# A change to a kernel

A Trainium2 kernel in raw Bass. Each change is traced through the code before it is run; then its result is given, and at the end why.

## The inputs

From the reference program:

~~~python
D_MODEL = 2048
BATCH = 1
SEQ = 256
DEPTH = 1
GMLP_CHUNK = 128
GMLP_GROUPS = 4
GMLP_GROUP_DIM = 128
GMLP_WIDTH = GMLP_GROUPS * GMLP_GROUP_DIM
DN_HEADS = 8
DN_HEAD_DIM = 128
DN_WIDTH = DN_HEADS * DN_HEAD_DIM
DN_CONV = 4
DN_CHUNK = 64
XA_HEADS = 4
XA_HEAD_DIM = 128
XA_WIDTH = XA_HEADS * XA_HEAD_DIM
N_MEM = 256
MIX_WIDTH = GMLP_WIDTH + DN_WIDTH + XA_WIDTH
EPS = 1e-6
SEG_WIDTHS = (GMLP_WIDTH, GMLP_WIDTH, GMLP_WIDTH,
              DN_WIDTH, DN_WIDTH, DN_WIDTH, DN_WIDTH, DN_HEADS, DN_HEADS,
              XA_WIDTH, XA_WIDTH)
IN_WIDTH = sum(SEG_WIDTHS)
SPLIT_POINTS = tuple(sum(SEG_WIDTHS[:i + 1]) for i in range(len(SEG_WIDTHS) - 1))
CHUNK = 64
Q_BLOCK = 2 * CHUNK
HEAD_DIM = 128
SB_HEADS = 8
FOX_HEADS = 8
SB_WIDTH = SB_HEADS * HEAD_DIM
FOX_WIDTH = FOX_HEADS * HEAD_DIM
IN_SPLITS = [SB_WIDTH, SB_WIDTH, SB_WIDTH,
             FOX_WIDTH, FOX_WIDTH, FOX_WIDTH,
             FOX_HEADS,
             D_MODEL, D_MODEL]
PEER_HEADS = 8
def setup_inputs(seed=0):
    out = dict(first_inputs(seed))
    for name, value in second_inputs(seed + 1).items():
        if name != "x":
            out[name + "_2"] = value
    return out
def setup_inputs(seed=0):
    import zlib
    import numpy as np
    out = dict(_drawn_inputs(seed))
    spreads = {}
    factors = {'mem_norm_g': 4.917,
     'norm_mix_gain_2': 2.681,
     'norm_final_gain_2': 7.358,
     'norm_ffn_gain_2': 4.768}
    for name, (base, spread) in spreads.items():
        noise = np.random.default_rng([zlib.crc32(name.encode()), seed]).standard_normal(out[name].shape)
        drawn = base * np.exp(spread * noise) if base else spread * noise
        out[name] = __import__('jax').numpy.asarray(drawn.astype(out[name].dtype))
    for name, factor in factors.items():
        out[name] = (out[name] * factor).astype(out[name].dtype)
    return out
~~~

## The kernel

This version passes the check below. Parts that the changes do not touch are left out, as marked.

~~~python
import concourse.bass as bass
from concourse import mybir
from concourse.alu_op_type import AluOpType as ALU
from contextlib import ExitStack
F32 = mybir.dt.float32
F32R = mybir.dt.float32r
U32 = mybir.dt.uint32
ACT = mybir.ActivationFunctionType
AX = mybir.AxisListType.X
P = 128
D = 2048
KT = D // P
S = 256
TT = S // P
# ... lines 15 to 23 left out
LEVELS = 6
TAPS = 4
TOPK = 16
# ... lines 27 to 33 stand in the diff
U_KV = 0
U_IN = U_KV + KV_UNITS
U_OUT = U_IN + IN_UNITS
# ... lines 37 to 39 left out
U_Q = U_OUT2 + OUT_UNITS
U_EXP = U_Q + OUT_UNITS
U_END = U_EXP + EXPERT_CHUNKS * CHUNK_UNITS
# ... lines 43 to 49 stand in the diff
    import numpy as np
    a, b = np.arange(P)[:, None], np.arange(P)[None, :]
    same = (a // CHUNK) == (b // CHUNK)
# ... lines 53 to 63 left out
def first_unit(kind, e):
    return U_EXP + KT * ORDER.index((kind, e))
# ... lines 66 to 80 left out
def program(nc, ap, out, g_dram):
    ctx = ExitStack()
    with ctx:
        base = [16512]
        def at(name, shape, off, dt=F32):
            return nc.alloc_sbuf_tensor_at(name, shape, dt, offset=off)
        def take(nbytes):
            off = base[0]
            base[0] += (nbytes + 31) // 32 * 32
            assert base[0] <= 229344, base[0]
            return off
        def sem(name):
# ... lines 93 to 100 stand in the diff
        xhi = at("xhi", [P, KT, S], o_hi, F32R)
        xlo = at("xlo", [P, KT, S], o_lo, F32R)
        take(64)
        o_whi = take(16 * K)
        whi = at("whi", [P, 4, HALF, P], o_whi, F32R)
        wlo = at("wlo", [P, 4, HALF, P], take(16 * K), F32R)
        cst = at("cst", [P, NCONST, P], take(NCONST * 512))
        gains = at("gains", [P, 6, KT], take(6 * KT * 4))
# ... lines 109 to 112 left out
        rstd = at("rstd", [P, S], take(S * 4))
        o_A = base[0]
        assert all((o - o_whi) % 1024 == 1024 - 64 for o in (o_T, o_hi, o_lo, o_A))
        A = lambda k: o_A + int(k * K)
        def c(n):
            return cst[:, n, :]
        ab_bias, a_log, f_bias, eps = small[:, 16:32], small[:, 32:40], small[:, 40:48], small[:, 9:10]
        ident = c(IDENT)
# ... lines 121 to 144 left out
        red = at("red", [P, S], A(64.5))
# ... lines 146 to 169 left out
        sm = A(64.5)
# ... lines 171 to 198 left out
        fcol = at("fcol", [P, TT, 8], sm + 192)
        f8 = at("f8", [8, S], sm + 128 + K)
        ft8 = at("ft8", [8, S], sm + 128 + K)
        cf8 = at("cf8", [8, S], sm + 128 + 2 * K)
        skt = at("skt", [P, 16, P], A(48))
# ... lines 204 to 212 stand in the diff
        tl = at("tl", [P, 8, TOPK], A(60.5), U32)
# ... lines 214 to 220 stand in the diff
        gst = at("gst", [P, 2, P, 16], A(32))
        offs = (o_T, A(0), A(16))
        hidden = [at(f"hidden{n}", [P, KT, S], o) for n, o in enumerate(offs)]
# ... lines 224 to 240 stand in the diff
        hi_ready, lo_ready, pe_half = sem("hi_ready"), sem("lo_ready"), sem("pe_half")
        evac = [sem("evac0"), sem("evac1")]
        v_chain, a_chain = sem("v_chain"), sem("a_chain")
        cst_in, x_ld, tab_ld, out_st = (sem(n) for n in ("cst_in", "x_ld", "tab_ld", "out_st"))
        mem_ld = [sem(f"mem_ld{q}") for q in range(4)]
        norm_sq, norm_red, norm_sum, norm_std = (sem(n) for n in ("norm_sq", "norm_red", "norm_sum", "norm_std"))
# ... lines 247 to 249 left out
        def sg(name):
            if name not in signals:
                signals[name] = sem(name)
            return signals[name]
        def gated(e):
            up = hid_upper if e < EXPERT_CHUNKS - 2 else (xhi, xlo)[e % 2]
            return up, hid_lower[e % 3]
        GH = HEADS // 2
# ... lines 258 to 261 left out
        val = (banks[:, 6:8, :].rearrange("p b n -> p (b n)"), banks[:, 0:2, :].rearrange("p b n -> p (b n)"))
        scan_o, scan_ds, scan_ss = banks[:, 2, :], banks[:, 3:5, :].rearrange("p b n -> p (b n)"), banks[:, 5, :]
        def pq(g):
            two = banks[:, 6:8, :] if g % 2 == 0 else banks[:, 0:2, :]
            return two[:, 0, :], two[:, 1, :]
# ... lines 267 to 273 stand in the diff
                lead = i * 8 + (2 * (u0 + j) - 6)
                if not (isinstance(lead, int) and lead <= 0):
                    sp.wait_ge(lo_ready, lead)
                n = i * RING + j
                sp.dma_start(raw[:, j, :, :].rearrange("p k m -> p (k m)"),
# ... lines 279 to 284 left out
            sp.dma_start(cst[:], ap["consts"]).then_inc(cst_in, 16)
            load(ap["w_kv"], U_KV, 0, 1)
            sp.dma_start(X[:], ap["x"]).then_inc(x_ld, 16)
            sp.dma_start(cw[:], ap["conv"]).then_inc(cst_in, 16)
            sp.dma_start(wab[:], ap["w_abf"]).then_inc(cst_in, 16)
            sp.dma_start(small[:, 0:1], ap["dn_g"]).then_inc(cst_in, 16)
            sp.dma_start(small[:, 1:9], ap["gmlp_ln"]).then_inc(cst_in, 16)
            sp.dma_start(small[:, 16:48], ap["head_rows"]).then_inc(cst_in, 16)
# ... lines 293 to 298 left out
            sp.wait_ge(sg("xa_out"), 1)
            sp.dma_start(wst[:], ap["ws"]).then_inc(tab_ld, 16)
            sp.dma_start(bs_row[:], ap["bs"]).then_inc(tab_ld, 16)
# ... lines 302 to 306 left out
            stream(ap["w_br"], BR_UNITS, U_BR)
            stream(ap["w_out2"], OUT_UNITS, U_OUT2)
            sp.wait_ge(sg("merged"), KT // 2)
# ... lines 310 to 320 stand in the diff
                with pool.Fori(u0 // RING, u1 // RING) as i:
                    for j in range(RING):
                        for h in range(2):
                            s = (2 * j + h) % 4
                            pool.wait_ge(hi_ready, i * 8 + (2 * j + h + 1))
                            pool.tensor_tensor(wlo[:, s, :, :], raw[:, j, h * HALF:(h + 1) * HALF, :],
                                               whi[:, s, :, :].bitcast(F32), ALU.subtract).then_inc(lo_ready, 1)
# ... lines 328 to 333 left out
        def _(act):
            step = Chain(act, a_chain)
            def conv_unit(i, u0, d):
                j = d % RING
                act.wait_ge(raw_in[j], i * 16 + 16 * ((u0 + d) // RING + 1))
                for h in range(2):
                    lead = i * 8 + (2 * (u0 + d) + h - 3)
                    if not (isinstance(i, int) and lead <= 0):
                        act.wait_ge(pe_half, lead)
                    act.activation(whi[:, (2 * j + h) % 4, :, :], raw[:, j, h * HALF:(h + 1) * HALF, :],
                                   ACT.Copy).then_inc(hi_ready, 1)
            def segment(u0, n, body=None, first=False, after=None):
                def run(i):
                    for j in range(RING):
                        if u0 + j + 1 < U_END or not isinstance(i, int):
                            conv_unit(i, u0, j + 1)
                        if body:
                            body(i, j, u0)
                        if after and j in after:
                            after[j]()
                if after is not None:
                    assert n == RING
                    return run(0)
                if first:
                    run(0)
                with act.Fori(1 if first else 0, n // RING) as i:
                    run(i)
            def into(dst, func):
                def body(i, j, u0):
                    act.wait_ge(pe_half, i * 8 + (2 * (u0 + j) + 2))
                    act.activation(dst[:, bass.ds(i * RING + j, 1), :], unit_ps[:, j % 2:j % 2 + 1, 0:S], func
                                   ).then_inc(evac[j % 2], 1)
                return body
            def wait_units(u):
                act.wait_ge(evac[0], u // 2)
                act.wait_ge(evac[1], u // 2)
            def norm_squares(n, src, ready, dst=T16):
# ... lines 371 to 376 stand in the diff
                    act.wait_ge(evac[u % 2], (u0 + u) // 2 + 1)
                    act.activation(bhi[:, u, :], X[:, u, :], ACT.Copy, scale=gain(u)).then_inc(sg("res_hi"), 1)
                    if second is not None:
                        act.activation(sq2[:, u, :], X[:, u, :], ACT.Square, scale=second(u))
                    act.activation(T16[:, u, :], X[:, u, :], ACT.Square).then_inc(sg("res_sq"), 1)
            def rsqrt_of(dst, sums, n):
                step(act.activation(dst, sums, ACT.Ln, scale=1.0 / n, bias=eps))
                return act.activation(dst, dst, ACT.Exp, scale=-0.5)
            def norm_root(n, dst=rstd):
                act.wait_ge(norm_sum, n + 1)
                rsqrt_of(dst[:], psf[:, 0:S], D).then_inc(norm_std, 1)
            def upper_quarter(q, ready, src=T16, dst=xhi):
                act.wait_ge(*ready)
                act.activation(dst[:, 4 * q:4 * q + 4, :], src[:, 4 * q:4 * q + 4, :], ACT.Copy).then_inc(lin_hi, 1)
            def upper(ready, src=T16, dst=xhi):
# ... lines 392 to 422 left out
            for n in range(8):
                act.activation(xa_p[:, n, :], psf[:, 1024 + n * S:1024 + (n + 1) * S], ACT.Exp, bias=nx[:, n:n + 1],
                               accum_out=rs[:, n:n + 1]).then_inc(sg("xa_exp"), 1)
# ... lines 426 to 535 left out
            for g in range(2):
                act.wait_ge(sg("fx_max"), g + 1)
                for n in range(2 * GH):
                    src = za_g[g][:, n * P:(n + 1) * P] if n < GH else za_g[g][:, GH * P + (n - GH) * S:GH * P + (n - GH + 1) * S]
                    col = slice(2 * GH * g + n, 2 * GH * g + n + 1)
                    act.activation(src, src, ACT.Exp, bias=nfx[:, col], accum_out=rfx[:, col]).then_inc(sg("fx_exp"), 1)
            for g in range(2):
                act.wait_ge(sg("fx_pt_mm"), g + 1)
                act.activation(zb_g[g], at_banks[g][:, 0:SCORES], ACT.Copy).then_inc(sg("fx_pt"), 1)
# ... lines 545 to 554 left out
            def gather(g16):
                b = g16 % 2
                if g16 >= 2:
                    act.wait_ge(sg(f"gate_store{b}"), g16 // 2 * 16)
                    act.wait_ge(sg("gated_first"), g16 - 1)
                for q in range(4):
                    act.wait_ge(sg("gate_mm"), g16 * 16 + (4 * q + 4))
                    act.activation(gst[:, b, :, 4 * q:4 * q + 4].rearrange("p e t -> p t e"),
                                   ps[:, q, :].rearrange("p (t e) -> p t e", t=4), ACT.Copy).then_inc(sg("gate_out"), 1)
# ... lines 564 to 569 stand in the diff
                else:
                    act.wait_ge(sg("gated_first"), S // ONEHOTS)
                    for b in range(2):
# ... lines 573 to 611 stand in the diff
                    load_gates(EXPERT_CHUNKS - 2)
                    quarter(3, {})
                elif kind == "up":
# ... lines 615 to 618 left out
                    segment(u0 + 4, 12)
                elif e == EXPERT_CHUNKS - 3:
# ... lines 621 to 642 stand in the diff
            def gain_col(gain, k):
                return gains[:, gain, k:k + 1]
            def scale_tiles(ks, src, gain, by, dst, done):
                for k in ks:
                    ins = dve.scalar_tensor_tensor(dst[:, k, :], src[:, k, :], gain(k), by[:], ALU.mult, ALU.mult)
                    if done is not None and k % 4 == 3:
                        ins.then_inc(done, 1)
            def lower_quarter(n, q, src=T16, hi=xhi, lo=xlo):
                dve.wait_ge(lin_hi, 4 * n + q + 1)
                dve.tensor_tensor(lo[:, 4 * q:4 * q + 4, :], src[:, 4 * q:4 * q + 4, :],
                                  hi[:, 4 * q:4 * q + 4, :].bitcast(F32), ALU.subtract).then_inc((lin_lo, lin_lo2)[q // 2], 1)
# ... lines 654 to 656 left out
            def residual_tiles(n, u0, gain, two=False):
                for u in range(OUT_UNITS):
                    dve.wait_ge(pe_half, 2 * (u0 + u) + 2)
                    dve.tensor_tensor(X[:, u, :], unit_ps[:, u % 2, 0:S], X[:, u, :], ALU.add).then_inc(evac[u % 2], 1)
# ... lines 661 to 677 left out
            def segment(u0, n, body):
                with dve.Fori(0, n // RING) as i:
                    for j in range(RING):
                        dve.wait_ge(pe_half, i * 8 + (2 * (u0 + j) + 2))
                        body(i, j).then_inc(evac[j % 2], 1)
# ... lines 683 to 691 left out
            def tile_sum(dst, src, done=None):
                ins = dve.tensor_reduce(dst, src.rearrange("p k n -> p n k"), AX, ALU.add)
                step(ins) if done is None else ins.then_inc(done, 1)
# ... lines 695 to 698 left out
            def add_to_x(i, j):
                return dve.tensor_tensor(blk(X, i, j), unit_ps[:, j % 2:j % 2 + 1, 0:S], blk(X, i, j), ALU.add)
# ... lines 701 to 874 left out
            dve.scalar_tensor_tensor(rstd[:], psf[:, 512:512 + S], 1.0 / D, rstd[:], ALU.mult, ALU.add).then_inc(sg("mean_sq"), 1)
# ... lines 876 to 950 left out
            with dve.Fori(0, BR_UNITS // 2) as i:
                ga = sga[:, bass.ds(i * 2, 2), :].rearrange("p a n -> p (a n)")
                gb = sgb[:, bass.ds(i * 2, 2), :].rearrange("p a n -> p (a n)")
                dve.wait_ge(pe_half, i * 4 + (2 * U_BR + 2))
                dve.tensor_tensor(ga, unit_ps[:, 0, :], ga, ALU.mult).then_inc(evac[0], 1)
                dve.wait_ge(pe_half, i * 4 + (2 * U_BR + 4))
                dve.tensor_tensor(gb, unit_ps[:, 1, :], gb, ALU.mult).then_inc(evac[1], 1)
                dve.wait_ge(evac[1], i + (U_BR // 2 + 1))
                dve.tensor_tensor(ga, ga, gb, ALU.add).then_inc(sg("merged"), 1)
            lower(L_MERGED, sga)
            residual_tiles(1, U_OUT2, lambda k: gain_col(G_FFN, k))
            dve.wait_ge(norm_std, N_X3 + 1)
# ... lines 963 to 968 left out
            def top16(vals, idx, src):
                work = rest[:, 0:src.shape[-1]]
                step(dve.max(vals[:, 0:8], src))
                step(dve.max_index(idx[:, 0:8], vals[:, 0:8], src))
# ... lines 973 to 1006 stand in the diff
                    ins.then_inc(sg("gate_arg"), 1)
                else:
                    step(ins)
            dve.wait_ge(sg("gate_exp"), 1)
            for t in range(TT):
# ... lines 1012 to 1014 left out
                dve.tensor_tensor(g3, g3, gs[:].unsqueeze(2).broadcast_to([P, 8, TOPK]), ALU.mult).then_inc(sg("picked"), 1)
# ... lines 1016 to 1021 left out
            def onehots(g16):
                for b8 in range(0, ONEHOTS, 8):
# ... lines 1024 to 1038 stand in the diff
            onehots(0)
            for g16 in range(1, S // ONEHOTS):
                onehots(g16)
                gate_first(g16 - 1)
            gate_first(S // ONEHOTS - 1)
            def gate_quarter(e, q):
                upper, lower_ = gated(e)
                if q == 0 and e == 0:
# ... lines 1047 to 1054 stand in the diff
                    elif e:
                        dve.wait_ge(pe_half, 2 * (first_unit("down", e - 1) + KT))
                ks = slice(4 * q, 4 * q + 4)
                h = hidden[e % 3][:, ks, :]
                h4 = h.rearrange("p a (g n) -> p a g n", g=16)
# ... lines 1060 to 1095 stand in the diff
                return nc.tensor.matmul(o, lhsT, rhs, start=start, stop=stop, **k)
            beats = [0]
            def pause(k, z):
# ... lines 1099 to 1103 left out
            def unit_body(u, j, hi, lo, par, paired=False, fresh=None, between=None, paused=False):
                s0 = (2 * j) % 4
                o = unit_ps[:, j % 2, :]
                if not (isinstance(par, int) and par == 0):
                    pe.wait_ge(evac[j % 2], par)
                for h in range(2):
                    def tile(k):
                        return k + HALF * (j % 2) if paired else k + HALF * h
                    def upper_x(k):
                        if fresh is not None and k % 4 == 0:
                            pe.wait_ge(*fresh(tile(k) // 4)[0])
                    def lower_x(k):
                        if fresh is not None and k % 4 == 0:
                            pe.wait_ge(*fresh(tile(k) // 4)[1])
# ... lines 1118 to 1132 left out
                    def with_lower_w(stop):
                        pe.wait_ge(lo_ready, u * 2 + (2 * j + h + 1))
# ... lines 1135 to 1143 left out
                    z.then_inc(pe_half, 1)
                    if between is not None and h == 0:
                        between()
            def split(n):
                return lambda q: ((lin_hi, 4 * n + q + 1), ((lin_lo, lin_lo2)[q // 2], 2 * n + q % 2 + 1))
            def tiles(n):
                return lambda q: ((sg("res_hi"), KT * n + 4 * q + 4), (sg("res_lo"), KT * n + 4 * q + 4))
            def gates_of(e):
# ... lines 1152 to 1199 stand in the diff
                    z = mm(psf[:, 0:S], ones, halves[:, h, :], h == 0, h == 1)
                z.then_inc(norm_sum, 1)
            def tile_sums(reds, squares, two=False):
                pe.wait_ge(norm_red, reds)
                mm(psf[:, 0:S], ones, red[:], True, False)
                if two:
                    mm(psf[:, 512:512 + S], ones, red_sq2, True, False)
                for k in range(12, KT):
                    pe.wait_ge(*squares(k))
                    z = mm(psf[:, 0:S], ones, T16[:, k, :], False, k == KT - 1)
                    if two:
                        z = mm(psf[:, 512:512 + S], ones, sq2[:, k, :], False, k == KT - 1)
                z.then_inc(norm_sum, 1)
            def by_tile(n):
                return lambda k: (sg("res_sq"), KT * n + k + 1)
            def tr(o, i, idn=None):
                return nc.tensor.transpose(o, i, ident if idn is None else idn)
# ... lines 1217 to 1378 left out
            last = lambda h: h % 4 == 3
# ... lines 1380 to 1435 left out
            def wait_units(u):
                pe.wait_ge(evac[0], u // 2)
                pe.wait_ge(evac[1], u // 2)
# ... lines 1439 to 1500 left out
                weighted_values(g, sg("wv_mm"))
            segment(U_BR, BR_UNITS, paired=True, fresh=split(L_ATT))
            segment(U_OUT2, OUT_UNITS, fresh=split(L_MERGED))
# ... lines 1504 to 1515 stand in the diff
                for t in range(TT):
                    for a in range(3):
                        z = tr(psf[:, 2048 + (4 * t + a) * P:2048 + (4 * t + a + 1) * P], picks[:, t, a, :])
                z.then_inc(sg("picks_t"), 1)
            def gates(g16):
                for q in range(4):
                    if g16:
                        pe.wait_ge(sg("gate_out"), g16 * 4 + (q - 3))
                    if q % 2 == 0:
                        pe.wait_ge(sg("oh2"), g16 * 2 + (q // 2 + 1))
                    for b in range(4 * q, 4 * q + 4):
                        pe.wait_ge(sg("oh"), g16 * 16 + (b + 1))
# ... lines 1528 to 1553 stand in the diff
    from concourse.bass_utils import run_bass_kernel_spmd
    def units(w):
        k, n = w.shape
        return w.reshape(k // P, P, n // P, P).transpose(2, 1, 0, 3).reshape(n // P, P, k)
# ... lines 1558 to 1566 left out
    w2 = x["w_in_2"][0]
    cuts2 = np.cumsum([0] + [1024] * 6 + [8, 2048, 2048])
    qa, ka, va, qb, kb, vb, fl, ga, gb = (w2[:, cuts2[i]:cuts2[i + 1]] for i in range(9))
# ... lines 1570 to 1584 stand in the diff
        "dn_g": x["dn_norm_g"][0].reshape(P, 1),
        "gmlp_ln": np.concatenate([column(x["gmlp_ln_g"][0]), column(x["gmlp_ln_b"][0])], 1),
        "ws": x["gmlp_ws"][0].transpose(2, 0, 1),
        "bs": x["gmlp_bs"][0].reshape(1, GROUPS * P),
# ... lines 1589 to 1596 left out
        "w_exp": np.concatenate([(up if kind == "up" else down)[e] for kind, e in ORDER]),
    }
# ... lines 1599 to 1607 stand in the diff
~~~

## The check

Each version is built for the chip and then run in the instruction-level simulator with its race detector on. The run must end, and the outputs must be finite and agree with the reference within bounds. A version can fail by a data race, a semaphore race, a deadlock, NaN or inf, wrong values, a read of memory that it has not written, or a refusal by the build. The simulator fills memory that was never written with NaN and refuses most reads of bytes that still belong to an earlier tile.

## Change 1, to the kernel above

~~~diff
--- before.py
+++ after.py
@@ -27,7 +27,9 @@
 RING = 4
 HALF = KT // 2
 ONEHOTS = 16
-GATE_GROUPS = (0,) + (1, 1, 1, 2) * 3 + (1, 0, 0)
+PAIRS = TOPK + 7 * 8 + 8
+GATE_START = 7
+GATE_GROUPS = (0,) * GATE_START + (1, 1, 0) * 8 + (0,)
 KV_UNITS, IN_UNITS, OUT_UNITS, IN2_UNITS, BR_UNITS = 8, 52, KT, 80, KT // 2 * 2
 EXPERT_CHUNKS = 8
 CHUNK_UNITS = 2 * KT
@@ -43,7 +45,7 @@
 AHEAD = 3
 IDENT, ONES, TRI_LE, TRI_LT, TRI_GT, C64_LE, C64_GT, IOTA, LEVEL0 = range(9)
 NCONST = LEVEL0 + LEVELS
-G_MEM, G_LN, G_FINAL, G_MIX, G_FFN = range(5)
+G_MEM, G_LN, G_FINAL, G_MIX, G_FFN, G_OUT = range(6)
 N_MEM, N_X, N_X1, N_X3, N_OUT = range(5)
 L_MEM, L_X, L_MIXED, L_IN2, L_ATT, L_MERGED, L_EXP = range(7)
 def shape_constants():
@@ -93,8 +95,7 @@
             return ctx.enter_context(nc.semaphore(name))
         K = 1024
         raw = at("raw", [P, RING, KT, P], take(32 * K))
-        o_X = take(16 * K)
-        X = at("X", [P, KT, S], o_X)
+        X = at("X", [P, KT, S], take(16 * K))
         o_T = take(16 * K)
         T16 = at("T16", [P, KT, S], o_T)
         o_hi, o_lo = take(16 * K), take(16 * K)
@@ -204,9 +205,11 @@
         picks = at("picks", [P, TT, 3, P], A(24))
         sc = at("sc", [P, TT, 16, P], A(32))
         cand = at("cand", [P, 8, S], A(48))
+        pairs = at("pairs", [P, 8, PAIRS], A(48))
+        over = at("over", [P, 8, TOPK], A(62.125))
+        tail = at("tail", [P, 8, TOPK], A(62.625))
         v16 = at("v16", [P, 16, TOPK], A(56))
         i16 = at("i16", [P, 16, TOPK], A(57), U32)
-        if16 = at("if16", [P, 16, TOPK], A(58))
         ts = at("ts", [P, 8, TOPK], A(59))
         ti = at("ti", [P, 8, TOPK], A(59.5), U32)
         th = at("th", [P, 8, TOPK], A(60), U32)
@@ -214,7 +217,7 @@
         thf = at("thf", [P, 8, TOPK], A(61))
         tlf = at("tlf", [P, 8, TOPK], A(61.5))
         gs = at("gs", [P, 8], A(62))
-        rest = at("rest", [P, 2 * P], A(63))
+        rest = at("rest", [P, P], A(63.25))
         sel = at("sel", [P, 3, S], A(64.25))
         oh1 = at("oh1", [P, ONEHOTS, P], A(48))
         oh2 = at("oh2", [P, ONEHOTS, P], A(56))
@@ -224,17 +227,13 @@
         hid_lower = [at(f"hid_lower{n}", [P, KT, S], o, F32R) for n, o in enumerate(offs)]
         hid_upper = at("hid_upper", [P, KT, S], A(48), F32R)
         gch = at("gch", [P, 16, KT, 16], A(32))
-        Xt = at("Xt", [P, 4, TT, 4 * P], o_X)
-        gain_row = at("gain_row", [P, 4, 4 * P], A(16))
-        sq_out = at("sq_out", [P, 4, TT, 4 * P], o_T)
-        Xg = at("Xg", [P, 4, TT, 4 * P], A(32))
-        ssq = at("ssq", [P, TT, 4], sm)
-        rfin = at("rfin", [P, TT], sm + 32)
         banks = ctx.enter_context(nc.psum_tensor("banks", [P, 8, 512], F32))
         unit_ps = banks[:, 0:2, :]
         ps = banks[:, 2:8, :]
         psf = ps.rearrange("p b n -> p (b n)")
-        down_ps = lambda G, t: banks[:, 2 + 2 * (G % 2) + t, :]
+        iota_ps = banks[:, 7, 3 * P:4 * P]
+        first_ps = banks[:, 7, 2 * P:3 * P]
+        index_ps = banks[:, 7, 0:2 * P]
         ps_a = banks[:, 4:8, :].rearrange("p b n -> p (b n)")
         ps_b = banks[:, 0:4, :].rearrange("p b n -> p (b n)")
         raw_in = [sem(f"raw_in{r}") for r in range(RING)]
@@ -267,7 +266,7 @@
         block = ctx.enter_context(nc.Block())
         @block.sync
         def _(sp):
-            sp.dma_start(gains[:, 0:5, :], ap["gains"]).then_inc(sg("gains_in"), 16)
+            sp.dma_start(gains[:], ap["gains"]).then_inc(sg("gains_in"), 16)
             for q in range(4):
                 sp.dma_start(mem_in[:, 4 * q:4 * q + 4, :], ap["mem"][:, 4 * q:4 * q + 4, :]).then_inc(mem_ld[q], 16)
             def load(src, u0, i, j):
@@ -310,11 +309,6 @@
             sp.dma_start(skt[:], ap["sub_keys"]).then_inc(tab_ld, 16)
             stream(ap["w_q"], OUT_UNITS, U_Q)
             stream(ap["w_exp"], EXPERT_CHUNKS * CHUNK_UNITS, U_EXP)
-            rows_of = out.rearrange("(t p) (q n) -> q p t n", p=P, n=4 * P)
-            for q, sem_, n in ((0, sg("fin_act"), TT), (2, sg("fin_dve"), TT), (1, sg("fin_act"), 2 * TT), (3, sg("fin_dve"), 2 * TT)):
-                sp.wait_ge(sem_, n)
-                sp.dma_start(rows_of[q], Xg[:, q, :, :]).then_inc(out_st, 16)
-            sp.wait_ge(out_st, 4 * 16)
         @block.gpsimd
         def _(pool):
             def lower(u0, u1):
@@ -371,6 +365,21 @@
                 for q in range(4):
                     act.wait_ge(*ready[q])
                     act.activation(dst[:, 4 * q:4 * q + 4, :], src[:, 4 * q:4 * q + 4, :], ACT.Square).then_inc(norm_sq, 1)
+            def residual_segment(n, u0):
+                def squares(k0, n):
+                    act.activation(T16[:, k0:k0 + n, :], X[:, k0:k0 + n, :], ACT.Square).then_inc(norm_sq, 1)
+                segment(u0, 8)
+                wait_units(u0 + 4)
+                squares(0, 4)
+                segment(u0 + 8, 4)
+                wait_units(u0 + 8)
+                squares(4, 4)
+                segment(u0 + 12, 4, after={})
+                wait_units(u0 + 12)
+                squares(8, 4)
+                for k in range(12, KT):
+                    act.wait_ge(evac[k % 2], (u0 + k) // 2 + 1)
+                    squares(k, 1)
             def residual_tiles(u0, gain, second=None):
                 for u in range(OUT_UNITS):
                     conv_unit(0, u0, u + 1)
@@ -564,6 +573,11 @@
                 act.wait_ge(sg("gate_out"), g16 * 4 + 4)
                 act.dma_start(g_dram[g16],
                               gst[:, b, :, :].rearrange("p e t -> p (e t)")).then_inc(sg(f"gate_store{b}"), 16)
+            def upper_halves():
+                act.wait_ge(sg("gated_first"), S // ONEHOTS)
+                act.wait_ge(sg("gate_mm"), S)
+                for q in range(4):
+                    act.activation(hid_upper[:, 4 * q:4 * q + 4, :], hidden[0][:, 4 * q:4 * q + 4, :], ACT.Copy).then_inc(sg("hid_hi"), 1)
             def load_gates(e):
                 if e > 1:
                     act.wait_ge(sg("gates_used"), 4 * (e - 1))
@@ -573,39 +587,30 @@
                         act.wait_ge(sg(f"gate_store{b}"), 8 * 16)
                 act.dma_start(gch[:], g_dram[:, :, e * (KT * 16):(e + 1) * (KT * 16)].rearrange("g p n -> p g n")
                               ).then_inc(sg("gate_in"), 16)
+            scf = sc[:].rearrange("p t a n -> p (t a n)")
+            for n in range(8):
+                act.wait_ge(sg("key_scores"), n + 1)
+                act.activation(scf[:, n * 512:(n + 1) * 512], ps[:, n % 5, :], ACT.Copy).then_inc(sg("key_out"), 1)
             def exp_gates():
                 act.wait_ge(sg("gate_arg"), 1)
                 g3 = picks[:, :, 2, :]
                 act.activation(g3, g3, ACT.Exp).then_inc(sg("gate_exp"), 1)
-            def token_rows(q):
-                act.wait_ge(sg("xt_mm"), q + 1)
-                for t in range(TT):
-                    act.activation(Xt[:, q, t, :], down_ps(q, t), ACT.Copy).then_inc(sg("xt_out"), 1)
-            def load_gain():
-                act.wait_ge(pe_half, 2 * (first_unit("down", EXPERT_CHUNKS - 3) + KT))
-                act.dma_start(gain_row[:], ap["gain_row"]).then_inc(sg("gain_row"), 16)
-            def squares(q):
-                act.wait_ge(sg("down_out"), TT * (4 * (EXPERT_CHUNKS - 1) + q + 1))
-                for t in range(TT):
-                    act.activation(sq_out[:, q, t, :], Xt[:, q, t, :], ACT.Square, accum_out=ssq[:, t, q:q + 1]).then_inc(sg("ssq"), 1)
             for kind, e in ORDER:
                 u0 = first_unit(kind, e)
                 gelu = into(hidden[e % 3], ACT.Gelu_apprx_tanh) if kind == "up" else None
                 quarter = lambda q, after: segment(u0 + 4 * q, 4, gelu and into_at(hidden[e % 3], 4 * q), after=after)
                 into_at = lambda dst, k0: into(dst[:, k0:k0 + 4, :], ACT.Gelu_apprx_tanh)
-                if (kind, e) == ("up", 1):
-                    quarter(0, {2: lambda: token_rows(0), 3: lambda: token_rows(1)})
-                    quarter(1, {})
-                    quarter(2, {2: lambda: token_rows(2), 3: lambda: token_rows(3)})
-                    quarter(3, {3: exp_gates})
-                elif (kind, e) == ("up", 2):
-                    done = 0
+                if (kind, e) in (("up", 1), ("up", 2)):
                     for q in range(4):
                         after = {}
                         for j in range(4):
-                            n = GATE_GROUPS[4 * q + j]
-                            after[j] = lambda g0=done, n=n: [gather(g) for g in range(g0, g0 + n)]
-                            done += n
+                            n = KT * (e - 1) + 4 * q + j
+                            if n == GATE_START - 1:
+                                after[j] = exp_gates
+                            elif GATE_GROUPS[n]:
+                                after[j] = lambda g=sum(GATE_GROUPS[:n]): gather(g)
+                            elif n == 2 * KT - 1:
+                                after[j] = upper_halves
                         quarter(q, after)
                 elif (kind, e) == ("up", EXPERT_CHUNKS - 1):
                     segment(u0, 12, gelu)
@@ -621,22 +626,14 @@
                     segment(u0, 12)
                     quarter(3, {0: lambda: load_gates(EXPERT_CHUNKS - 1)})
                 elif e == EXPERT_CHUNKS - 2:
-                    segment(u0, 4)
-                    quarter(1, {1: load_gain})
-                    segment(u0 + 8, 8)
+                    segment(u0, KT)
                 else:
-                    quarter(0, {})
-                    for q in range(1, 4):
-                        quarter(q, {})
-                        squares(q - 1)
-                    squares(3)
-            act.wait_ge(sg("mean_sq"), 2)
-            rsqrt_of(rfin[:], rfin[:], D).then_inc(norm_std, 1)
-            act.wait_ge(norm_std, N_OUT + 1)
-            act.wait_ge(sg("xg"), 6)
-            for q in range(2):
-                for t in range(TT):
-                    act.activation(Xg[:, q, t, :], Xg[:, q, t, :], ACT.Copy, scale=rfin[:, t:t + 1]).then_inc(sg("fin_act"), 1)
+                    residual_segment(N_OUT, u0)
+            norm_root(N_OUT)
+            for q in range(4):
+                act.wait_ge(sg("result"), q + 1)
+                act.dma_start(out[:, 4 * q:4 * q + 4, :], T16[:, 4 * q:4 * q + 4, :]).then_inc(out_st, 16)
+            act.wait_ge(out_st, 4 * 16)
         @block.vector
         def _(dve):
             step = Chain(dve, v_chain)
@@ -973,34 +970,43 @@
                 step(dve.match_replace(work, vals[:, 0:8], src, -3.0e38))
                 step(dve.max(vals[:, 8:16], work))
                 step(dve.max_index(idx[:, 8:16], vals[:, 8:16], work))
-            scf = sc[:].rearrange("p t a n -> p (t a n)")
-            for n in range(8):
-                dve.wait_ge(sg("key_scores"), n + 1)
-                dve.tensor_copy(scf[:, n * 512:(n + 1) * 512], ps[:, n % 6, :]).then_inc(sg("key_out"), 1)
-            dve.wait_ge(sg("key_out"), 8)
             heads = lambda t: t.rearrange("p (h k) -> p h k", h=8)
             for t in range(TT):
                 for hp in range(16):
+                    if hp % 4 == 0:
+                        dve.wait_ge(sg("key_out"), 4 * t + hp // 4 + 1)
                     top16(v16[:, hp, :], i16[:, hp, :], sc[:, t, hp, :])
-                step(dve.tensor_copy(if16[:], i16[:]))
+                if t == 0:
+                    dve.wait_ge(sg("iota"), 1)
+                    dve.wait_ge(sg("key_out"), 8)
                 v4_ = v16[:].rearrange("p (h two) k -> p h two k", two=2)
-                i4_ = if16[:].rearrange("p (h two) k -> p h two k", two=2)
+                step(dve.tensor_copy(index_ps, i16[:].rearrange("p a k -> p (a k)")))
+                i4_ = index_ps.rearrange("p (h two k) -> p h two k", two=2, k=TOPK)
+                first, second = first_ps.rearrange("p (h k) -> p h k", h=8), v4_[:, :, 1, :]
+                step(dve.tensor_copy(first, v4_[:, :, 0, :]))
+                dve.tensor_tensor(pairs[:, :, 0:TOPK], first[:, :, 0:1].broadcast_to([P, 8, TOPK]), second, ALU.add)
+                dve.tensor_tensor(pairs[:, :, TOPK:PAIRS - 8].rearrange("p h (i j) -> p h i j", j=8),
+                                  first[:, :, 1:8].unsqueeze(3).broadcast_to([P, 8, 7, 8]),
+                                  second[:, :, 0:8].unsqueeze(2).broadcast_to([P, 8, 7, 8]), ALU.add)
+                step(dve.tensor_tensor(pairs[:, :, PAIRS - 8:PAIRS], first[:, :, 8:TOPK], second[:, :, 0:1].broadcast_to([P, 8, 8]), ALU.add))
                 for h in range(8):
-                    step(dve.tensor_tensor(cand[:, h, :].rearrange("p (i j) -> p i j", i=TOPK),
-                                           v4_[:, h, 0, :].unsqueeze(2).broadcast_to([P, TOPK, TOPK]),
-                                           v4_[:, h, 1, :].unsqueeze(1).broadcast_to([P, TOPK, TOPK]), ALU.add))
-                for h in range(8):
-                    top16(ts[:, h, :], ti[:, h, :], cand[:, h, :])
-                step(dve.tensor_scalar(th[:], ti[:], 4, None, ALU.logical_shift_right))
-                step(dve.tensor_scalar(tl[:], ti[:], 15, None, ALU.bitwise_and))
+                    top16(ts[:, h, :], ti[:, h, :], pairs[:, h, :])
+                step(dve.tensor_scalar(th[:], ti[:], 3, None, ALU.logical_shift_right))
+                step(dve.tensor_scalar(tl[:], ti[:], 7, None, ALU.bitwise_and))
                 step(dve.tensor_copy(thf[:], th[:]))
                 step(dve.tensor_copy(tlf[:], tl[:]))
-                iota16 = cst[:, IOTA, 0:TOPK].unsqueeze(1).broadcast_to([P, P, TOPK])
+                step(dve.scalar_tensor_tensor(over[:], thf[:], float(PAIRS // 8 - 1), tlf[:], ALU.is_equal, ALU.mult))
+                step(dve.tensor_scalar(tail[:], thf[:], 1.0, 8.0, ALU.is_equal, ALU.mult))
+                step(dve.tensor_scalar(thf[:], thf[:], -1.0, 0.0, ALU.add, ALU.max))
+                step(dve.tensor_tensor(tlf[:], tlf[:], over[:], ALU.subtract))
+                step(dve.tensor_tensor(thf[:], thf[:], over[:], ALU.add))
+                step(dve.tensor_tensor(tlf[:], tlf[:], tail[:], ALU.add))
+                iota16 = iota_ps[:, 0:TOPK].unsqueeze(1).broadcast_to([P, P, TOPK])
                 c3 = cand[:].rearrange("p h (k j) -> p (h k) j", j=TOPK)
                 c4 = cand[:].rearrange("p h (k j) -> p h k j", j=TOPK)
                 for half, pos in enumerate((thf, tlf)):
                     step(dve.tensor_tensor(c3, iota16, pos[:].rearrange("p h k -> p (h k)").unsqueeze(2).broadcast_to([P, P, TOPK]), ALU.is_equal))
-                    step(dve.tensor_tensor(c4, c4, i4_[:, :, half, :].unsqueeze(2).broadcast_to([P, 8, TOPK, TOPK]), ALU.mult))
+                    step(dve.tensor_tensor(c4, i4_[:, :, half, :].unsqueeze(2).broadcast_to([P, 8, TOPK, TOPK]), c4, ALU.mult))
                     step(dve.tensor_reduce(picks[:, t, half, :], c3, AX, ALU.add))
                 ins = dve.tensor_tensor(heads(picks[:, t, 2, :]), ts[:], ts[:, :, 0:1].broadcast_to([P, 8, TOPK]), ALU.subtract)
                 if t == TT - 1:
@@ -1024,15 +1030,16 @@
                     if g16:
                         dve.wait_ge(sg("gate_mm"), g16 * ONEHOTS + (b8 + 8 - ONEHOTS))
                     row = sel[:, 1, g16 * ONEHOTS + b8:g16 * ONEHOTS + b8 + 8]
-                    dve.tensor_tensor(oh2[:, b8:b8 + 8, :], c(IOTA).unsqueeze(1).broadcast_to([P, 8, P]),
+                    dve.tensor_tensor(oh2[:, b8:b8 + 8, :], iota_ps.unsqueeze(1).broadcast_to([P, 8, P]),
                                       row.unsqueeze(2).broadcast_to([P, 8, P]), ALU.is_equal).then_inc(sg("oh2"), 1)
                     for b in range(b8, b8 + 8):
                         col = lambda a: sel[:, a, g16 * ONEHOTS + b:g16 * ONEHOTS + b + 1]
-                        dve.tensor_scalar(oh1[:, b, :], c(IOTA), col(0), col(2), ALU.is_equal, ALU.mult).then_inc(sg("oh"), 1)
+                        dve.tensor_scalar(oh1[:, b, :], iota_ps, col(0), col(2), ALU.is_equal, ALU.mult).then_inc(sg("oh"), 1)
             def gate_first(g16):
                 if g16 == 0:
-                    dve.wait_ge(evac[0], (U_EXP + KT) // 2)
-                    dve.wait_ge(evac[1], (U_EXP + KT) // 2)
+                    u = first_unit("up", 0)
+                    dve.wait_ge(evac[0], (u + KT) // 2)
+                    dve.wait_ge(evac[1], (u + KT) // 2)
                 dve.wait_ge(sg("gate_out"), g16 * 4 + 4)
                 h = hidden[0][:, :, g16 * ONEHOTS:(g16 + 1) * ONEHOTS]
                 dve.tensor_tensor(h, h, gst[:, g16 % 2, 0:KT, :], ALU.mult).then_inc(sg("gated_first"), 1)
@@ -1047,8 +1054,9 @@
                     dve.wait_ge(sg("gated_first"), S // ONEHOTS)
                     dve.wait_ge(sg("gate_mm"), S)
                 elif q == 0:
-                    dve.wait_ge(evac[0], (U_EXP + KT * (e + 1)) // 2)
-                    dve.wait_ge(evac[1], (U_EXP + KT * (e + 1)) // 2)
+                    u = first_unit("up", e)
+                    dve.wait_ge(evac[0], (u + KT) // 2)
+                    dve.wait_ge(evac[1], (u + KT) // 2)
                     dve.wait_ge(sg("gate_in"), 16 * e)
                     if e >= EXPERT_CHUNKS - 2:
                         dve.wait_ge(pe_half, 2 * (first_unit("up", EXPERT_CHUNKS - 1) + KT))
@@ -1060,36 +1068,33 @@
                 if e:
                     dve.tensor_tensor(h4, h4, gch[:, :, ks, :].rearrange("p g a n -> p a g n"), ALU.mult).then_inc(sg("gates_used"), 1)
                     dve.wait_ge(sg("gates_used"), 4 * (e - 1) + q + 1)
-                step(dve.tensor_copy(upper[:, ks, :], h))
+                if e:
+                    step(dve.tensor_copy(upper[:, ks, :], h))
+                else:
+                    dve.wait_ge(sg("hid_hi"), q + 1)
                 dve.tensor_tensor(lower_[:, ks, :], h, upper[:, ks, :].bitcast(F32), ALU.subtract).then_inc(sg("hid_lo"), 1)
-            def add_group(e, q):
-                dve.wait_ge(pe_half, 2 * (first_unit("down", e) + 4 * q + 4))
-                for t in range(TT):
-                    dve.tensor_tensor(Xt[:, q, t, :], down_ps(4 * e + q, t), Xt[:, q, t, :], ALU.add).then_inc(sg("down_out"), 1)
-            dve.wait_ge(sg("xt_out"), 4 * TT)
             for e in range(EXPERT_CHUNKS):
+                u0 = first_unit("down", e)
                 if e < EXPERT_CHUNKS - 2:
                     for q in range(4):
                         gate_quarter(e, q)
-                for q in range(4):
-                    if EXPERT_CHUNKS - 3 <= e < EXPERT_CHUNKS - 1:
+                if e < EXPERT_CHUNKS - 3:
+                    segment(u0, KT, add_to_x)
+                elif e == EXPERT_CHUNKS - 1:
+                    for k in range(KT):
+                        dve.wait_ge(pe_half, 2 * (u0 + k) + 2)
+                        dve.tensor_tensor(X[:, k, :], unit_ps[:, k % 2, 0:S], X[:, k, :], ALU.add).then_inc(evac[k % 2], 1)
+                        if k == 13:
+                            dve.wait_ge(norm_sq, 8 + 3)
+                            tile_sum(red[:], T16[:, 0:12, :], norm_red)
+                else:
+                    for q in range(4):
                         gate_quarter(e + 1, q)
-                    add_group(e, q)
-                    if e == EXPERT_CHUNKS - 1 and q < 3:
-                        if q == 0:
-                            dve.wait_ge(sg("gain_row"), 16)
-                        dve.wait_ge(sg("down_out"), TT * (4 * e + q + 1))
-                        for t in range(TT):
-                            dve.tensor_tensor(Xg[:, q, t, :], Xt[:, q, t, :], gain_row[:, q, :], ALU.mult).then_inc(sg("xg"), 1)
-            dve.wait_ge(sg("ssq"), 4 * TT)
-            dve.tensor_reduce(rfin[:], ssq[:], AX, ALU.add).then_inc(sg("mean_sq"), 1)
+                        for j in range(4):
+                            dve.wait_ge(pe_half, 2 * (u0 + 4 * q + j) + 2)
+                            add_to_x(q, j).then_inc(evac[j % 2], 1)
             dve.wait_ge(norm_std, N_OUT + 1)
-            dve.wait_ge(sg("xg"), 6)
-            for t in range(TT):
-                dve.tensor_scalar(Xg[:, 2, t, :], Xg[:, 2, t, :], rfin[:, t:t + 1], None, ALU.mult).then_inc(sg("fin_dve"), 1)
-            for t in range(TT):
-                dve.scalar_tensor_tensor(Xg[:, 3, t, :], Xt[:, 3, t, :], rfin[:, t:t + 1], gain_row[:, 3, :], ALU.mult, ALU.mult
-                                         ).then_inc(sg("fin_dve"), 1)
+            scale_tiles(range(KT), X, lambda k: gain_col(G_OUT, k), rstd, T16, sg("result"))
         @block.tensor
         def _(pe):
             def mm(o, lhsT, rhs, start=True, stop=True, **k):
@@ -1152,48 +1157,12 @@
                 return lambda q: ((sg("hid_lo"), 4 * e + q + 1),) * 2
             def unit(u, hi=xhi, lo=xlo, fresh=None, between=None):
                 unit_body(u - u % 2, u % 2, hi, lo, u // 2, False, fresh, between)
-            def segment(u0, n, paired=False, hi=xhi, lo=xlo, fresh=None, between=None, par=None):
-                par = u0 // 2 if par is None else par
+            def segment(u0, n, paired=False, hi=xhi, lo=xlo, fresh=None, between=None):
                 for j in range(2):
-                    unit_body(u0, j, hi, lo, par, paired, fresh if j == 0 or paired else None, between if j == 0 else None, j == 1)
+                    unit_body(u0, j, hi, lo, u0 // 2, paired, fresh if j == 0 or paired else None, between if j == 0 else None, j == 1)
                 with pe.Fori(1, n // 2) as i:
                     for j in range(2):
-                        unit_body(i * 2 + u0, j, hi, lo, i + par, paired)
-            def token_rows(q):
-                if q == 0:
-                    pe.wait_ge(sg("key_out"), 8)
-                if q >= 2:
-                    pe.wait_ge(sg("xt_out"), TT * (q - 1))
-                for t in range(TT):
-                    for n in range(4):
-                        z = tr(down_ps(q, t)[:, n * P:(n + 1) * P], X[:, 4 * q + n, t * P:(t + 1) * P])
-                z.then_inc(sg("xt_mm"), 1)
-            def down(e):
-                hi, lo = gated(e)
-                u0 = first_unit("down", e)
-                for g in range(4):
-                    G = 4 * e + g
-                    if G >= 2:
-                        pe.wait_ge(sg("down_out"), TT * (G - 1))
-                    for kq in range(4):
-                        u = u0 + 4 * g + kq
-                        if g == 0:
-                            pe.wait_ge(sg("hid_lo"), 4 * e + kq + 1)
-                        for h in range(2):
-                            s = (2 * u + h) % 4
-                            wh, wl = (w[:, s, :, :].rearrange("p k m -> p (k m)") for w in (whi, wlo))
-                            def products(x, w, last=False):
-                                for k in range(2):
-                                    for t in range(TT):
-                                        z = mm(down_ps(G, t), x[:, 4 * kq + 2 * h + k, t * P:(t + 1) * P], w[:, k * 4 * P:(k + 1) * 4 * P],
-                                               start=w is wh and x is hi and kq == 0 and h == 0 and k == 0,
-                                               stop=last and kq == 3 and h == 1 and k == 1)
-                                return z
-                            pe.wait_ge(hi_ready, 2 * u + h + 1)
-                            products(hi, wh)
-                            products(lo, wh)
-                            pe.wait_ge(lo_ready, 2 * u + h + 1)
-                            products(hi, wl, True).then_inc(pe_half, 1)
+                        unit_body(i * 2 + u0, j, hi, lo, i + u0 // 2, paired)
             def norm_sums(n, halves):
                 for h in range(2):
                     pe.wait_ge(norm_red, 2 * n + h + 1)
@@ -1504,12 +1473,13 @@
             segment(U_Q, OUT_UNITS, False, bhi, blo, tiles(1), lambda: tile_sums(7, by_tile(1)))
             wait_units(U_EXP)
             pe.wait_ge(tab_ld, 48)
+            mm(iota_ps, ident, c(IOTA)).then_inc(sg("iota"), 1)
             for n in range(8):
-                if n >= 6:
-                    pe.wait_ge(sg("key_out"), n - 5)
+                if n >= 5:
+                    pe.wait_ge(sg("key_out"), n - 4)
                 for b in range(4):
                     t, hp = n // 4, 4 * (n % 4) + b
-                    z = mm(ps[:, n % 6, b * P:(b + 1) * P], T16[:, hp, t * P:(t + 1) * P], skt[:, hp, :])
+                    z = mm(ps[:, n % 5, b * P:(b + 1) * P], T16[:, hp, t * P:(t + 1) * P], skt[:, hp, :])
                 z.then_inc(sg("key_scores"), 1)
             def transpose_picks():
                 pe.wait_ge(sg("picked"), TT)
@@ -1528,26 +1498,21 @@
                         mm(ps[:, q, (b % 4) * P:(b % 4 + 1) * P], oh2[:, b, :], oh1[:, b, :]).then_inc(sg("gate_mm"), 1)
             for kind, e in ORDER:
                 u0 = first_unit(kind, e)
-                if (kind, e) == ("up", 2):
-                    g16 = 0
-                    for n, groups in enumerate(GATE_GROUPS):
-                        unit_body(u0 + n - n % 2, n % 2, xhi, xlo, (U_EXP + 2 * KT + n) // 2)
-                        if n == 0:
+                if (kind, e) in (("up", 1), ("up", 2)):
+                    for n in range(KT):
+                        unit_body(u0 + n - n % 2, n % 2, xhi, xlo, (u0 + n) // 2)
+                        m = KT * (e - 1) + n
+                        if m == GATE_START - 1:
                             transpose_picks()
-                        for _ in range(groups):
-                            gates(g16)
-                            g16 += 1
-                elif (kind, e) == ("up", 1):
-                    token_rows(0)
-                    token_rows(1)
-                    segment(u0, 8, par=(U_EXP + KT) // 2)
-                    token_rows(2)
-                    token_rows(3)
-                    segment(u0 + 8, 8, par=(U_EXP + KT) // 2 + 4)
+                        if GATE_GROUPS[m]:
+                            gates(sum(GATE_GROUPS[:m]))
                 elif kind == "up":
-                    segment(u0, KT, fresh=split(L_EXP) if e == 0 else None, par=(U_EXP + KT * e) // 2)
+                    segment(u0, KT, fresh=split(L_EXP) if e == 0 else None)
+                elif e < EXPERT_CHUNKS - 1:
+                    segment(u0, KT, False, *gated(e), gates_of(e))
                 else:
-                    down(e)
+                    segment(u0, KT, False, *gated(e), gates_of(e))
+                    tile_sums(8, lambda k: (norm_sq, 8 + 3 + (k - 11)))
 def kernel(**inputs):
     import numpy as np
     import concourse.bacc as bacc
@@ -1570,15 +1535,14 @@
     br = np.stack([x["w_branch_a_2"][0], x["w_branch_b_2"][0]])
     br = br.reshape(2, KT // 2, P, KT // 2, 2, P).transpose(3, 0, 2, 4, 1, 5).reshape(BR_UNITS, P, D)
     up = units(x["expert_u_2"][0].T).reshape(EXPERT_CHUNKS, KT, P, D)
-    down = x["expert_v_2"][0].reshape(EXPERT_CHUNKS, 4, 4, P, 4, 4 * P).transpose(0, 4, 1, 3, 2, 5).reshape(EXPERT_CHUNKS, KT, P, D)
+    down = x["expert_v_2"][0].reshape(EXPERT_CHUNKS, KT, P, KT, P).transpose(0, 3, 2, 1, 4).reshape(EXPERT_CHUNKS, KT, P, D)
     small = np.stack([x["dn_dt_bias"][0], np.zeros(8, np.float32), x["dn_a_log"][0], x["b_forget_2"][0]])
     arrays = {
         "mem": features(x["mem"][0]),
         "x": features(x["x"][0]),
         "consts": shape_constants(),
         "gains": np.stack([column(x[n].reshape(-1)) for n in
-                           ("mem_norm_g", "ln_g", "final_g", "norm_mix_gain_2", "norm_ffn_gain_2")], 1),
-        "gain_row": np.broadcast_to(x["norm_final_gain_2"].reshape(1, 4, 4 * P), (P, 4, 4 * P)),
+                           ("mem_norm_g", "ln_g", "final_g", "norm_mix_gain_2", "norm_ffn_gain_2", "norm_final_gain_2")], 1),
         "conv": x["conv_w"][0].reshape(TAPS, 24, P).transpose(2, 1, 0),
         "w_abf": np.concatenate([da, db, fl], 1).reshape(KT, P, 24).transpose(1, 0, 2),
         "head_rows": np.broadcast_to(small.reshape(1, 32), (P, 32)),
@@ -1599,9 +1563,9 @@
     arrays = {k: np.ascontiguousarray(v) for k, v in arrays.items()}
     nc = bacc.Bacc("TRN2", target_bir_lowering=False, num_devices=1)
     ap = {k: nc.dram_tensor(f"in_{k}", v.shape, mybir.dt.from_np(v.dtype), kind="ExternalInput").ap() for k, v in arrays.items()}
-    out = nc.dram_tensor("out", (S, D), F32, kind="ExternalOutput").ap()
+    out = nc.dram_tensor("out", (P, KT, S), F32, kind="ExternalOutput").ap()
     g_dram = nc.dram_tensor("gates", (16, P, P * 16), F32, kind="Internal").ap()
     program(nc, ap, out, g_dram)
     r = run_bass_kernel_spmd(nc, [{f"in_{k}": v for k, v in arrays.items()}], core_ids=[0])
     y = r.results[0]["out"]
-    return y.reshape(1, S, D)
+    return y.transpose(2, 1, 0).reshape(1, S, D)
~~~

### Trace

1. Hunks in order.
- Constants: `PAIRS = 80`, `GATE_START = 7`, `GATE_GROUPS` of 32 entries.
- `G_OUT` is gains index 5.
- Buffers: `pairs`, `over`, `tail` added, `rest` moved and halved, `if16` dropped. `Xt`, `gain_row`, `sq_out`, `Xg`, `ssq`, `rfin` dropped. PSUM views `iota_ps`, `first_ps`, `index_ps` are in bank 7.
- SP: loads all six gain rows and no longer stores.
- ACT: `residual_segment`, `upper_halves` (`hid_hi`), key-score copies (`key_out`), gathers spread over up 1 and up 2, `norm_root(N_OUT)`, and the output stores.
- DVE: pair pruning, iota from PSUM, `add_to_x` for the down units, final scaling.
- PE: ordinary down segments on banks 0 and 1, key scores on five banks, `tile_sums(8, ...)`.
- Host: down weights, gains, output layout.

2. Do the SBUF views collide? `pairs` is 8·80·4 = 2560 bytes from A(48), inside `cand`. `gs` ends at 62.03K. `over` covers 62.125–62.625, `tail` 62.625–63.125, `rest` 63.25–63.75, and `sel` starts at 64.25. `rest` needs 128 columns for `sc` and 80 for `pairs`. The placement closes. `skt` covers A(48)–A(56) and PE reads it; the first `pairs` write follows `dve.wait_ge(sg("key_out"), 8)`, so every key matmul has finished.

3. Is the pruning right? With both lists sorted, a top-16 pair satisfies (i+1)(j+1) ≤ 16. The list has i=0 with 16 values, i=1..7 with j<8, and i=8..15 with j=0, which covers all of them. Decoding: index 5 gives hi 0, lo 5, hence (0,5). Index 13 gives hi 1, lo 5, `tail` 8, hence (0,13). Index 40 gives hi 5, lo 0, hence (4,0). Index 75 gives hi 9, lo 3, `over` 3, hence (8+3, 0). The decode holds.

4. Are the bank 7 operands legal? The Trainium skill's PSUM page allows a VectorE instruction one PSUM tensor input. `pairs` adds `first` (PSUM) and `second` (`v16`, SBUF). The compare takes `iota16` (PSUM) and `pos` (SBUF). The multiply takes `i4_` (PSUM) and `c4` (SBUF). `oh2` takes iota and an SBUF row, while `oh1` takes iota and SBUF pointer scalars. One PSUM tensor input each. Writes to `first_ps` and `index_ps` are fp32, a 4-byte dtype, as that page requires.

5. Does anything overwrite iota? `mm(iota_ps, ident, c(IOTA))` writes columns 384–511. Key scores now use `n % 5`, banks 2–6. Gate matmuls use banks 2–5. `transpose_picks` starts at `psf` column 2048; for t=1 it writes 2560–2943, which is bank 7 columns 0–383. That hits `index_ps` and `first_ps`, but only after `pe.wait_ge(sg("picked"), TT)`, past DVE's last read of them. A start flag clears bits, not data, so iota survives. DVE waits on `iota` at t=0 before touching bank 7.

6. Key scores. PE n=5 reuses bank 2 and waits `key_out` 1; n=7 waits 3. ACT copies chunk n, and DVE for t=1, hp=4 waits `key_out` 6, which is chunk 5, the right one. Gates(0) later overwrites banks 2–5; it needs `oh`, which follows DVE's `key_out` 8. `gst` overlays `sc`, and the gather follows `gate_mm`, so DVE has finished with `sc`. No loop of waits: ACT reaches this point before up 0, and PE needs nothing newer from ACT than these copies.

7. Gate schedule. Seven zeros, eight times (1,1,0), one zero: 32 entries, sum 16. At m=6 PE ends unit 6 and then transposes the picks; ACT evacuates unit 6 and runs `exp_gates`, which frees DVE to raise `picked`. At m=7 PE runs gates(0) and ACT gathers 0; at m=10 gather(2) waits `gated_first` 1, which DVE reaches after onehots(1). The last gather is at m=29; m=31 has no group and gets `upper_halves`. Each gates(g) needs `gate_out` 4g−3 at q=0, from gather(g−1), already issued. Up 2 writes `hidden[2]` over `picks` only after the m=6 transposes. No cycle.

8. Does `upper_halves` race? It waits `gated_first` 16 and `gate_mm` 256, so the onehots under `hid_upper` (A(48)–A(64)) are consumed and `hidden[0]` is final. DVE waits `hid_hi` q+1 before overwriting quarter q in place, so ACT's read precedes it.

9. Evac counts. Down units now increment `evac` once each, and PE, ACT and DVE all count from `first_unit`. Each unit waits for its predecessor of the same parity, so increments from ACT and DVE cannot swap. `gate_quarter` at chunk e waits `(u + KT) // 2`, consistent. In chunk 5, `load_gates(7)` at unit 12 needs `gates_used` 24; DVE reaches gate_quarter(6,3) after evacuating unit 11, which PE can finish. The middle lines of ORDER are left out; the printed gates imply up 7 before down 5.

10. Final norm. Chunk 7 uses `xlo` and `hid_lower[1]`, so `T16` is free once down 7 units are evacuated. ACT squares raise `norm_sq` to 9, 10, 11, then 12..15. DVE at k=13 waits 11; ACT gets there after unit 11's evacuation plus converting unit 15, which needs unit 13's halves (28). Unit 13 needs only evac 11, and DVE evacuates 13 before waiting, so there is no deadlock. PE waits `norm_red` 8, one past the 7 used before, and then 12..15. The starting values of those counters lie in lines left out, but 8 squares from two four-quarter norms and the printed 7 agree.

11. Output. `norm_root` waits `norm_sum` 5. DVE's overwrite of `T16` follows `norm_std`, hence PE's reads. `result` rises per four tiles, ACT stores each quarter and waits 64. The transpose (2,1,0) of (P, KT, S) gives token rows with feature k·128+p. Down weights become [e, n, p, k, m], matching lhsT. The gains array has six rows, filling `gains[:]`.

12. Adjacent DVE instructions: two `pairs` adds lack a step, but they write disjoint columns and do not feed each other. The third is stepped and, in the strict FIFO that the TensorE page states for VectorE, follows them before `top16` reads.

13. Weighing: no fault was found. The riskiest new access is iota sharing bank 7 with the picks transposes, closed by the `picked` wait and columns ending at 383. Remaining doubt sits in lines left out. The forecast is a pass.

Verdict before the run: it passes the check (chance of passing: 85 in 100).

### Result

The version passed the check. It also gave the right result on a Trainium2 chip.

## Why change 1 passed

A near version failed with a data race:

~~~text
RaceCondition: Single-core race (core 0)
WRITE(pairs_148) without proper synchronization with prior op READ(skt_144) which is PE instruction #10707, but this WRITE is only synchronized with PE instructions through #10706.
Prior Instruction I-12242 :  PE Matmult out=[dt.float32@banks_set+3072:[[4096, 128], [1, 128]]] in=[dt.float32@skt_144_set:[[2048, 128], [1, 128]], dt.float32@T16_51_set+128:[[4096, 128], [1, 128]]] start_tensor_calc=True stop_tensor_calc=True tile_size=(128, 128) tile_position=(0, 0) 
[cut]
~~~

From that version to this one:

~~~diff
--- before.py
+++ after.py
@@ -979,4 +979,5 @@
                 if t == 0:
                     dve.wait_ge(sg("iota"), 1)
+                    dve.wait_ge(sg("key_out"), 8)
                 v4_ = v16[:].rearrange("p (h two) k -> p h two k", two=2)
                 step(dve.tensor_copy(index_ps, i16[:].rearrange("p a k -> p (a k)")))
~~~

The risky place is `pairs`, placed at `A(48)`, where `skt` also starts. `pairs` takes 8·80·4 = 2560 bytes per partition. A block of `skt` takes 512, so `pairs` covers blocks 0 to 4, and the key-score matmuls read those blocks again for the second token tile.

In trip t=0 the loop's own waits, `4 * t + hp // 4 + 1`, rise only to 4. That proves chunks n=0 to 3 finished and says nothing of n=4 to 7. The line that closes it is `dve.wait_ge(sg("key_out"), 8)` under `if t == 0:`. ACT raises `key_out` after copying a chunk whose `key_scores` increment PE has made, so eight means every read of `skt` is done.

The near version lacks exactly that line. Its message names WRITE(pairs_148) against READ(skt_144). The matmul printed writes `banks` at 3072, bank 6, and reads `T16` at offset 128 and `skt` at 0: n=4, b=0, the first one past `key_out` 4. The message agrees: the write is ordered only through #10706, and the read is #10707.

In the kernel before, DVE's own waits for `key_scores`, up to 8, ahead of the t loop guarded the same bytes under `cand`. The rule comes from the code and the message.

The trace in hindsight. Step 2 decided it: it found `skt` under `pairs` and closed the overlap with the `key_out` wait of 8, the line the near version lacks. It did not work out that the loop's waits reach only 4 in trip 0. The numbers of steps 2, 3, 5, 6, 7, 9 and 10 recount the same.

Step 9 leans on the unprinted middle of ORDER and step 10 on unprinted counter starts. Step 5 does not order PE's transposes into bank 7 against DVE's later iota reads there; the lines between are left out. Step 12 infers completion from FIFO order. The simulator pass settles these doubts for the check, and the chip run gave the right result.

To carry over. When a wait for all of a producer's chunks is split into per-chunk waits inside a loop, check whether the old wait also guarded a buffer that shares bytes with the producer's operand, and count what the first trip's waits really prove before the first write there.
